# A change to a kernel

A Trainium2 kernel in raw Bass. Each change is traced through the code before it is run; then its result is given, and at the end why.

## The inputs

From the reference program:

~~~python
D_MODEL = 1024
BATCH = 1
SEQ = 256
DEPTH = 1
MIX_WIDTH = D_MODEL
HEAD_DIM = 64
ATTN_WIDTH = MIX_WIDTH // 2
N_Q_HEADS = ATTN_WIDTH // HEAD_DIM
N_KV_HEADS = 2
KV_GROUP = N_Q_HEADS // N_KV_HEADS
KV_WIDTH = N_KV_HEADS * HEAD_DIM
WINDOW = 128
ATTN_BLOCK = 128
LRU_WIDTH = MIX_WIDTH - ATTN_WIDTH
LRU_BLOCKS = 8
LRU_BLOCK_W = LRU_WIDTH // LRU_BLOCKS
CONV_WIDTH = 4
LRU_C = 8.0
IN_SPLITS = [ATTN_WIDTH, ATTN_WIDTH + KV_WIDTH, ATTN_WIDTH + 2 * KV_WIDTH, ATTN_WIDTH + 2 * KV_WIDTH + LRU_WIDTH]
IN_COLS = ATTN_WIDTH + 2 * KV_WIDTH + 2 * LRU_WIDTH
N_EXPERTS = 32
TOP_K = 4
D_EXPERT = D_MODEL
SWIGLU_LIMIT = 7.0
SWIGLU_ALPHA = 1.702
MOE_BLOCK = 256
EPS = 1e-6
DEPTH_2 = 2
GRID_W = 64
ROPE_THETA = 10000.0
Q_BLOCK = 128
MLA_HEADS = 8
MLA_Q_LORA = 256
MLA_KV_LORA = 128
MLA_NOPE = 64
MLA_ROPE = 32
MLA_V = 64
MLA_QK = MLA_NOPE + MLA_ROPE
GQA_HEADS = 8
GQA_KV_HEADS = 2
GQA_HEAD_DIM = 64
POOL_WINDOWS = (2, 4, 8, 16)
POOL_GROUPS = 4
POOL_GROUP = 128
CONV_W = 3
def setup_inputs(seed=0):
    out = dict(first_inputs(seed))
    for name, value in second_inputs(seed + 1).items():
        if name != "x":
            out[name + "_2"] = value
    return out
def setup_inputs(seed=0):
    import zlib
    import numpy as np
    out = dict(_drawn_inputs(seed))
    spreads = {}
    factors = {'b_rg_a': 8.0,
     'b_rg_x': 8.0,
     'sinks': 8.0,
     'b_router': 3.63,
     'b_gu': 6.686,
     'b_down': 8.0,
     'mla_q_norm_g_2': 6.686,
     'mla_q_head_g_2': 7.095,
     'mla_k_head_g_2': 6.75,
     'gqa_q_head_g_2': 8.0,
     'gqa_k_head_g_2': 8.0,
     'ffn_conv_b_2': 5.591}
    for name, (base, spread) in spreads.items():
        noise = np.random.default_rng([zlib.crc32(name.encode()), seed]).standard_normal(out[name].shape)
        drawn = base * np.exp(spread * noise) if base else spread * noise
        out[name] = __import__('jax').numpy.asarray(drawn.astype(out[name].dtype))
    for name, factor in factors.items():
        out[name] = (out[name] * factor).astype(out[name].dtype)
    return out
~~~

## The kernel

This version passes the check below. Parts that the changes do not touch are left out, as marked.

~~~python
from contextlib import ExitStack
import numpy as np
import concourse.bass as bass
from concourse import mybir
F32 = mybir.dt.float32
F32R = mybir.dt.float32r
I32 = mybir.dt.int32
U32 = mybir.dt.uint32
ALU = mybir.AluOpType
ACT = mybir.ActivationFunctionType
AX = mybir.AxisListType
P = 128
T = 256
TT = T // P
D = 1024
DT = D // P
EPS = 1e-6
HD = 64
NH = 8
# ... lines 20 to 22 left out
MQ = 96
# ... lines 24 to 26 left out
PAD = 8
# ... lines 28 to 34 left out
NI, NG, NB, NW = 4, 16, 6, 26
BR = (2, 1, 0)
FIRST = ("w_gq1", "w_po0", "w_gkv", "w_po1")
HEAP = 21600
UNIT = 2048
DN_K = UNIT // T
# ... lines 41 to 47 stand in the diff
    def __init__(self, sem, per=0):
        self.sem, self.per = sem, per
    def at(self, count, run=None):
        return count if run is None else run * self.per + count
class Chain:
    def __init__(self, eng, raised, run=None):
        self.eng, self.raised, self.run, self.n = eng, raised, run, 0
    def mark(self, ins):
        self.n += 1
        ins.then_inc(self.raised.sem, 1)
    def settle(self):
        self.eng.wait_ge(self.raised.sem, self.raised.at(self.n, self.run))
    def step(self, ins):
        self.mark(ins)
        self.settle()
class Fills:
    def __init__(self, order, nbanks, first=0):
        self.order = [(x[0], x[1], x[2] if len(x) > 2 else first + n % nbanks) for n, x in enumerate(order)]
        self.index = {name: n for n, (name, _, _) in enumerate(self.order)}
        self.count = {"act": 0, "dve": 0}
        self.drain, self.prior, last = [], [], {}
        for n, (_, who, bank) in enumerate(self.order):
# ... lines 70 to 75 left out
    def full(self, name):
        return self.index[name] + 1
    def before(self, name):
        n = self.prior[self.index[name]]
        return None if n is None else self.drain[n]
# ... lines 81 to 118 left out
def constants():
# ... lines 120 to 128 left out
    parts["slots"] = np.tile(np.arange(T, dtype=float), (P, 1))
    parts["experts"] = np.tile(np.arange(NE, dtype=float), (P, 1))
    def rope(rot):
        rows = T // 64
# ... lines 133 to 163 left out
def build(nc, dram, out, stop=None):
# ... lines 165 to 173 left out
    with ctx:
# ... lines 175 to 183 left out
        h_hi, h_lo = sb("h_hi", [P, DT, T], F32R), sb("h_lo", [P, DT, T], F32R)
# ... lines 185 to 190 left out
        def const(name, n=None):
            o, w = CAT[name]
            return consts[:, o:o + (n or w)]
# ... lines 194 to 196 left out
        def v2(name, i=None):
            o, w = V2[name]
            return vec2[:, o:o + w] if i is None else vec2[:, o + i:o + i + 1]
# ... lines 200 to 255 left out
        sq = take(DT, T)
# ... lines 257 to 289 left out
        first = [("ss1", "dve"), ("bg", "act"), ("ad0", "act"), ("at0", "dve"), ("xr0", "act"), ("xr1", "act"), ("xg0", "act"),
# ... lines 291 to 360 left out
        L = {}
# ... lines 362 to 365 left out
        L["sq"], L["rs"], L["mk"] = tail(NH, T), tail(NH, T), tail(NH, T)
        L["stat"], L["rq"] = tail(3, 8), tail(4, 2 * NH)
        xgain = L["mk"]
# ... lines 369 to 374 left out
        L["cq"], L["ckv"], L["krope"] = take(2, T), take(T), take(T)
        L["gq"], L["gk"], L["gv"] = take(4, T), take(2, T), take(TT, P)
        L["pool"] = take(4, T + 2 * PAD)
        L["sumA"], L["sumB"] = take(T + 2 * PAD), take(T + 2 * PAD)
        L["mq"], L["mv"] = take(NH, T), take(TT, 512)
# ... lines 380 to 386 stand in the diff
        merged_hi, merged_lo = f_hi[:, 12:20, :], f_lo[:, 0:8, :]
        L["p"] = L["rs"].rearrange("p a b -> p (a b)")[:, 0:3 * 512].rearrange("p (a b) -> p a b", a=3)
        L["pT"] = L["sq"].rearrange("p a b -> p (a b)").rearrange("p (a b) -> p a b", a=4)
        L["h"] = L["mq"]
        summed = L["sq"], L["mk"]
        h_full = L["mk"]
        ff_t = L["rs"][:, 4:8, :]
        conv_t = L["mk"]
        silu_t = L["sq"]
        up_t = [L["sq"][:, 4:6, :], L["sq"][:, 6:8, :]]
        heads = [f"m{h}" for h in range(NH)] + [f"g{h}" for h in range(NH)]
        order = [("ss1", "dve"), ("cq", "dve"), ("ckv", "dve"), ("gq0", "dve"), ("gq1", "dve"), ("po0", "act"),
# ... lines 399 to 408 stand in the diff
            if i < 2 * NH:
                order.append((f"s_{att[i]}", "act"))
            if 2 <= i < 2 * NH + 2:
                order.append((f"t_{att[i - 2]}", "act"))
            if i < 4:
                order.append((f"ga{i + 8}", "act"))
            if i >= 4 and i % 2 == 0:
                order.append((f"o_{att[i - 4]}", "dve"))
        order += [(f"br{2 * h + r}{b}", "dve") for h in range(2) for b in BR for r in range(2)]
        order += [(f"wo{i}", "dve") for i in range(4)] + [("ss2", "dve")]
        order += [(f"up{f}", "dve") for f in range(FT)] + [(f"dn{i}", "dve", b) for i, b in enumerate(DOWN_BANKS)]
        LF = Fills(order, 8)
        assert len({LF.bank(x) for x in ("dn0", "dn1", "dn2", "dn3", "up20", "up21")}) == 6
        assert LF.bank("ss1") != LF.bank("dn3") and LF.bank("cq") not in [LF.bank(f"dn{i}") for i in (1, 2, 3)]
        lay_full = signal("lay_full", len(order))
        lay_drained = {"act": signal("lay_drained_act", LF.count["act"]),
                       "dve": signal("lay_drained_dve", LF.count["dve"])}
        l_dchain = signal("layer_dve_chain", LCH["dve"])
        l_pchain = signal("layer_pool_chain", LCH["pool"])
# ... lines 428 to 434 stand in the diff
            "hfull": 2, "hhi": 16, "whi": NW + FT + 10, "wlo": NW + FT + 10, "wused": 8, "fhi": FT, "flo": FT}.items()}
        def unit(n):
            if n < FT:
                src = piece(lay_stream, f"up{n // 2}", 8, 2)[:, :, :, P * (n % 2):P * (n % 2 + 1)]
                name, src = f"up{n // 2}", src.rearrange("p k g n -> p (k g) n")
            else:
                i, c = divmod(n - FT, 3)
# ... lines 442 to 446 left out
            if before < 2:
                free = (lay_full, LF.full("wo3"))
            elif before < FT:
                free = (lay_full, LF.full(f"up{before}"))
# ... lines 451 to 454 left out
        def early_unit(n):
            name, rows = (FIRST[n], DT) if n < NI else (f"ga{n - NI}", DT) if n < NG else (f"br{BR[(n - NG) % 3]}{(n - NG) // 3}", 4) if n < NG + NB else \
                (f"wo{n - NG - NB}", DT)
            hi, lo = (x[:, n % 2, :].rearrange("p (a b) -> p a b", a=rows) for x in (w_hi, w_lo))
            return name, piece(lay_stream, name, rows)[:, :, 0:hi.shape[2]], hi, lo
# ... lines 460 to 473 left out
        def partners(eng, pairs, half, first, last, done):
            for dst, src in pairs:
                for lo in range(first, last, 2 * half):
                    for a, b in ((lo, lo + half), (lo + half, lo)):
                        eng.dma_start(dst[a:a + half], src[b:b + half]).then_inc(done.sem, 16)
# ... lines 479 to 657 left out
        def _(pe):
# ... lines 659 to 683 left out
            product(b[:, 0:T], lambda k: const("ones"), lambda k: sq[:, k, :], DT).then_inc(mix_full.sem, 1)
# ... lines 685 to 754 left out
            product(mix("ssl")[:, 0:T], lambda k: const("ones"), lambda k: sq_lru[:, k, :], 4).then_inc(mix_full.sem, 1)
# ... lines 756 to 806 left out
            product(mix("ssa")[:, 0:T], lambda k: const("ones"), lambda k: sq_attn[:, k, :], 4).then_inc(mix_full.sem, 1)
# ... lines 808 to 851 left out
            mm(b[0:1, 64:96], const("ones", 1), chosen[:, 1, :], start=False, stop=True).then_inc(mix_full.sem, 1)
# ... lines 853 to 1074 left out
            for l in range(NL):
                def lay(name):
                    return opened(LF, lay_drained, name, l)
                def arrived(name):
                    pe.wait_ge(*lay_in.here(name, l))
                def tiles(name, w, cols, x, nk=DT, parts=P):
                    b = halves(lay(name), parts)
                    for a in range(2):
                        c = cols + parts * a
                        last = product(b[:, a, :], lambda k: w[:, k, c:c + parts], x, nk)
                    last.then_inc(lay_full.sem, 1)
                def squares(name, ones, x, groups, parts=P):
                    b = halves(lay(name), parts)
                    for a, (o, nk) in enumerate(groups):
                        last = product(b[:, a, :], lambda k: ones, lambda k: x[0:parts, o + k, :], nk)
                    last.then_inc(lay_full.sem, 1)
                def done(sig, n=1):
                    pe.wait_ge(S[sig].sem, S[sig].at(n, l))
                def drained_act(name):
                    pe.wait_ge(lay_drained["act"].sem, lay_drained["act"].at(LF.drain[LF.index[name]][1], l))
                def split_steps(out, w, cols, x, ks, nk):
                    hi, lo = w
                    for k in ks:
                        wh, wl = hi[:, k, cols:cols + P], lo[:, k, cols:cols + P]
                        mm(out, wh, x[0][:, k, :], start=k == 0, stop=False, skip_group_check=True)
# ... lines 1100 to 1106 stand in the diff
                            done("h1", 2 + k // 4)
                        wh, wl = hi[:, k, cols:cols + P], lo[:, k, cols:cols + P]
# ... lines 1109 to 1123 stand in the diff
                ss1 = lay("ss1")
                b = halves(lay("cq"))
                for k in range(DT):
                    done("xg", k + 1)
                    for a in range(2):
                        last = mm(b[:, a, :], w[:, k, P * a:P * (a + 1)], raw(k), start=k == 0 and a == 0, stop=k == DT - 1,
                                  skip_group_check=True)
                    if k == DT - 3:
                        if l == 0:
                            final_squares()
                        done("sq1", 4)
                        done("fold", 1)
                        product(ss1[:, 0:T], lambda k: const("ones"), lambda k: L["sq"][:, (0, 6, 7)[k], :], 3) \
                            .then_inc(lay_full.sem, 1)
                last.then_inc(lay_full.sem, 1)
                b = halves(lay("ckv"))
                product(b[:, 0, :], lambda k: w[:, k, 256:384], raw, DT)
                product(b[64:96, 1, :], lambda k: w[:, k, 384:416], raw, DT).then_inc(lay_full.sem, 1)
# ... lines 1142 to 1144 left out
                by_unit("gq1", 0)
                by_unit("po0", 1)
                arrived("w_gkv")
                w = piece(lay_stream, "w_gkv", 8)
                done("h1")
                b = halves(lay("gv"))
                for a in range(2):
                    last = product(b[:, a, 0:P], lambda k: L["h"][:, k, P * a:P * (a + 1)],
                                   lambda k: w[:, k, 256:384], DT)
                last.then_inc(lay_full.sem, 1)
                by_unit("gk", 2)
                by_unit("po1", 3)
# ... lines 1157 to 1172 stand in the diff
                            last = nc.tensor.transpose(bank[0:parts, T * a + P * t:T * a + P * (t + 1)],
                                                       column(a, t).to_broadcast([P, parts]), ident)
                    last.then_inc(lay_full.sem, 1)
                done("gstd")
                to_rows(lay("rgk"), lambda a, t: L["rq"][:, 3, NH * t + 2 * a:NH * t + 2 * a + 1], P)
                gates(1)
                done("lat")
                arrived("w_uq")
                w = piece(lay_stream, "w_uq", 2)
                for i in range(4):
                    tiles(f"uq{i}", w, 2 * MQ * i, lambda k: L["cq"][:, k, :], 2, MQ)
                arrived("w_ukv")
                w = piece(lay_stream, "w_ukv", 8)
                for i in range(4):
                    b = halves(lay(f"uk{i}"))
                    for a in range(2):
                        last = mm(b[0:HD, a, :], w[:, 2 * i + a, 0:HD], L["ckv"], start=True, stop=True)
                    last.then_inc(lay_full.sem, 1)
                for t in range(TT):
                    b = lay(f"uv{t}")
# ... lines 1193 to 1205 stand in the diff
                for i in range(2):
                    b = halves(lay(f"pl{i}"))
                    for a in range(2):
# ... lines 1209 to 1223 stand in the diff
                        if name[0] == "m":
                            q, k = L["mq"][0:MQ, n, :], L["mk"][0:MQ, n, :]
                        else:
                            r = slice(HD * (n % 2), HD * (n % 2) + HD)
                            q, k = L["gq"][r, n // 2, :], L["gk"][r, n // 4, :]
                        for a in range(2):
                            last = mm(b[:, a, :], q[:, P * a:P * (a + 1)], k, start=True, stop=True)
                        last.then_inc(lay_full.sem, 1)
                    if 2 <= i < 2 * NH + 2:
                        done("pnorm", i - 1)
                        b = lay(f"t_{att[i - 2]}")
# ... lines 1235 to 1239 left out
                        last.then_inc(lay_full.sem, 1)
                    if i < 4:
                        gates(i + 8)
                    if i == 2 * NH:
                        pe.wait_ge(lay_drained["dve"].sem, lay_drained["dve"].at(LF.drain[LF.index["pl1"]][1], l))
# ... lines 1245 to 1252 left out
                    if i >= 4 and i % 2 == 0:
# ... lines 1254 to 1263 left out
                        last.then_inc(lay_full.sem, 1)
                for r in range(2):
                    split_steps(pooled[r][:, 1, :], early_unit(NG)[2:], 2 * P * r + P, (o_hi[2], o_lo[2]), (3,), 4) \
                        .then_inc(lay_full.sem, 1)
                for n in range(1, NB):
# ... lines 1269 to 1273 left out
                    for r in range(2):
# ... lines 1275 to 1277 left out
                        last.then_inc(lay_full.sem, 1)
                for i in range(4):
# ... lines 1280 to 1290 left out
                    last.then_inc(lay_full.sem, 1)
# ... lines 1292 to 1309 left out
                last.then_inc(lay_full.sem, 1)
                plain(b, 0, range(4, DT)).then_inc(lay_full.sem, 1)
                plain(halves(lay("up1")), 1, range(DT)).then_inc(lay_full.sem, 1)
                for f in range(2, FT):
# ... lines 1314 to 1324 left out
                    last.then_inc(lay_full.sem, 1)
                for i in range(4):
                    b = halves(lay(f"dn{i}"))
                    for c in range(3):
# ... lines 1329 to 1340 left out
                        last.then_inc(S["wused"].sem if c < 2 else lay_full.sem, 1)
        @block.scalar
        def _(act):
            f = nc.scalar.activation
            def full(name):
                act.wait_ge(mix_full.sem, MIXFILLS.full(name))
                return psum[MIXFILLS.bank(name)]
# ... lines 1348 to 1359 left out
            f(sq[:, :, :], xT[:, :, :], ACT.Square).then_inc(sq_ready.sem, 1)
# ... lines 1361 to 1398 left out
            f(sq_lru, lru_a, ACT.Square).then_inc(sqm_ready.sem, 1)
# ... lines 1400 to 1411 left out
            def turned(h):
                b = full(f"pt{h}")
                f(pT[:, h % 2, :], b[:, 0:384], ACT.Copy).then_inc(mix_drained["act"].sem, 1)
# ... lines 1415 to 1425 left out
            f(sq_attn, attnT, ACT.Square).then_inc(sqm_ready.sem, 1)
# ... lines 1427 to 1430 left out
            f(bias_pair[:, :, :], bias_raw, ACT.Copy).then_inc(bias_split.sem, 1)
            if stop == "mix":
                return
            for i in range(4):
                dve_drained(f"mo{i}")
                f(sq_x1[:, 2 * i:2 * i + 2, :], xT[:, 2 * i:2 * i + 2, :], ACT.Square).then_inc(sqm_ready.sem, 1)
# ... lines 1437 to 1456 left out
            def next_input(at, u, e):
                act.wait_ge(xT_full.sem, xT_full.at(at, e))
                f(xgT.rearrange("p a b c -> p (a b c)"), psum[0], ACT.Copy).then_inc(xT_ready.sem, u)
            def single(e, at, u):
# ... lines 1461 to 1463 left out
                f(sgT, psum[3][:, 0:T], ACT.Copy).then_inc(sg_ready.sem, u)
# ... lines 1465 to 1467 left out
                f(y_sb, psum[2], ACT.Copy).then_inc(y_ready.sem, u)
            def double(e, at, u):
# ... lines 1470 to 1479 left out
                f(sg_both, psum[3], ACT.Copy).then_inc(sg_ready.sem, 2 * u)
# ... lines 1481 to 1483 left out
                f(y_c, psum[3], ACT.Copy).then_inc(y_ready.sem, u)
                act.wait_ge(y_full.sem, y_full.at(to + u, e))
                f(y_sb, psum[2], ACT.Copy).then_inc(y_ready.sem, u)
# ... lines 1487 to 1493 left out
            f(x_tok, psum[2], ACT.Copy).then_inc(x_ready.sem, R)
            b = full("gT")
            f(gateT[0:NE, :], b[0:NE, 0:T], ACT.Copy).then_inc(mix_drained["act"].sem, 1)
            act.wait_ge(xT_full.sem, R)
            f(xgT.rearrange("p a b c -> p (a b c)"), psum[0], ACT.Copy).then_inc(xT_ready.sem, R)
# ... lines 1499 to 1501 left out
            for i in range(4):
                act.wait_ge(x2_ready.sem, 2 * i + 2)
                f(sq[:, 2 * i:2 * i + 2, :], hT[:, 2 * i:2 * i + 2, :], ACT.Square).then_inc(sq_ready.sem, 1)
# ... lines 1505 to 1508 left out
            for l in range(NL):
                def full(name):
                    act.wait_ge(lay_full.sem, lay_full.at(LF.full(name), l))
                    return psum[LF.bank(name)]
                def own(name):
                    act.wait_ge(lay_drained["act"].sem, lay_drained["act"].at(LF.drain[LF.index[name]][1], l))
# ... lines 1515 to 1518 left out
                def ready(sig, n=1):
                    act.wait_ge(S[sig].sem, S[sig].at(n, l))
                def two(b):
                    return b.rearrange("p (a b) -> p a b", a=2)
                def lead(n):
                    name, src, hi, _ = early_unit(n)
                    act.wait_ge(*lay_in.here(name, l))
                    f(hi, src, ACT.Copy).then_inc(S["whi"].sem, 1)
                def gates(n):
                    o = 8 * (n % 3) + 2 * (n // 3)
                    out_of(f"ga{n}", L["gates"][:, o:o + 2, :], func=ACT.Tanh, scale=0.5)
                    lead(NI + n + 2)
                def out_dve(name):
                    act.wait_ge(lay_drained["dve"].sem, lay_drained["dve"].at(LF.drain[LF.index[name]][1], l))
                ready("vecs")
                lead(0)
                f(L["rs"][:, 1, :], c2, ACT.Sqrt).then_inc(S["std1"].sem, 1)
                ready("var1")
                f(L["rs"][:, 0, :], L["rs"][:, 0, :], ACT.Sqrt).then_inc(S["std1"].sem, 1)
                lead(1)
                out_dve("ckv")
                f(L["sq"][:, 0:2, :], L["cq"], ACT.Square)
                f(L["sq"][:, 2, :], L["ckv"], ACT.Square).then_inc(S["lsq"].sem, 1)
                ready("h1")
                for i in range(2):
                    f(h_hi[:, 4 * i:4 * i + 4, :], L["h"][:, 4 * i:4 * i + 4, :], ACT.Copy).then_inc(S["hhi"].sem, 1)
                full("gq1")
# ... lines 1546 to 1551 stand in the diff
                out_dve("gk")
                f(L["sq"][:, 3:7, :], L["gq"], ACT.Square)
                f(L["gates"][:, 0:2, :], L["gk"], ACT.Square).then_inc(S["gsq"].sem, 1)
                out_of("po1", L["pool"][:, 2:4, PAD:PAD + T])
                lead(5)
                ready("lvar")
                f(L["rs"][:, 0:2, :], L["rs"][:, 0:2, :], ACT.Sqrt).then_inc(S["lstd"].sem, 1)
                ready("gvar")
                f(L["rq"][:, 1, :], L["rq"][:, 1, :], ACT.Sqrt, scale=1.0 / HD)
                f(rgk, rgk, ACT.Sqrt).then_inc(S["gstd"].sem, 1)
                gates(0)
                gates(1)
                for i in range(4):
                    b = two(full(f"uq{i}"))[0:MQ]
                    f(L["mq"][0:MQ, 2 * i:2 * i + 2, :], b, ACT.Identity, scale=v2("q_head", 0)[0:MQ])
                    f(L["sq"][0:MQ, 2 * i:2 * i + 2, :], b, ACT.Square).then_inc(lay_drained["act"].sem, 1)
                own("uq3")
# ... lines 1569 to 1595 stand in the diff
                        b = two(full(f"s_{att[i]}"))
                        ready("nmax", i + 1)
                        scale = two(L["rq"][:, 0 if att[i][0] == "m" else 1, :])[:, :, int(att[i][1])]
                        st = L["stat"][:, i % 3, :]
                        pr = two(L["p"][:, i % 3, :])
                        f(pr[:, 0, :], b[:, 0, :], ACT.Exp, scale=scale[:, 0:1], bias=st[:, 2:3], accum_out=st[:, 4:5])
# ... lines 1602 to 1605 left out
                    if i < 4:
                        gates(i + 8)
                    if i >= 4 and i % 2 == 0:
                        n = int(att[i - 4][1])
                        f(o_hi[0 if att[i - 4][0] == "m" else 1][:, n // 2, :], full(f"o_{att[i - 4]}")[:, 0:T], ACT.Copy) \
# ... lines 1611 to 1623 left out
                for i in range(4):
# ... lines 1625 to 1628 left out
                    f(L["sq"][:, 2 * i:2 * i + 2, :], xT[:, 2 * i:2 * i + 2, :], ACT.Square).then_inc(S["sq2"].sem, 1)
                def leading(n):
# ... lines 1631 to 1633 left out
                    f(hi, src, ACT.Copy).then_inc(S["whi"].sem, 1)
                leading(2)
                ready("var2")
                f(L["rs"][:, 0, :], L["rs"][:, 0, :], ACT.Sqrt).then_inc(S["std2"].sem, 1)
                for i in range(2):
                    ready("hfull", i + 1)
                    f(h_hi[:, 4 * i:4 * i + 4, :], h_full[:, 4 * i:4 * i + 4, :], ACT.Copy).then_inc(S["hhi"].sem, 1)
                leading(3)
                ready("h2", 2)
                for ft in range(FT + 2):
# ... lines 1644 to 1660 left out
                    if ft >= 2:
                        ready("ffact", ft - 1)
                        f(f_hi[:, ft - 2, :], ff_t[:, (ft - 2) % 4, :], ACT.Copy).then_inc(S["fhi"].sem, 1)
                def squared(i):
                    out_dve(f"dn{i}")
                    f(L["sq"][:, 2 * i:2 * i + 2, :], xT[:, 2 * i:2 * i + 2, :], ACT.Square).then_inc(S["sq1"].sem, 1)
# ... lines 1667 to 1673 left out
        def _(dve):
# ... lines 1675 to 1677 left out
            def full(name):
                dve.wait_ge(mix_full.sem, MIXFILLS.full(name))
                return psum[MIXFILLS.bank(name)]
            def taken(ins):
                ins.then_inc(mix_drained["dve"].sem, 1)
            def own(name):
                dve.wait_ge(mix_drained["dve"].sem, MIXFILLS.drain[MIXFILLS.index[name]][1])
# ... lines 1685 to 1726 left out
            for i in range(2):
                dve.wait_ge(conv_base.sem, i + 1)
                for j in range(3):
                    for t in (2 * i, 2 * i + 1):
                        ins = v.scalar_tensor_tensor(out=xc[:, t, :], in0=xr[:, t, j:j + T], scalar=v1("conv_w", 4 * t + j),
# ... lines 1732 to 1774 left out
            def normalized(half):
# ... lines 1776 to 1781 left out
                v.tensor_tensor(probs[:, hs, P:3 * P], probs[:, hs, P:3 * P],
                                stat[:, 5, 1, hs].unsqueeze(2).to_broadcast([P, 4, T]), ALU.mult).then_inc(probs_ready.sem, 1)
# ... lines 1784 to 1786 left out
            for t in range(4):
                ins = v.scalar_tensor_tensor(out=merged[:, 4 + t, :], in0=lru_a[:, t, :], scalar=v1("g_lru", t),
# ... lines 1789 to 1796 left out
            for t in range(4):
                ins = v.scalar_tensor_tensor(out=merged[:, t, :], in0=attnT[:, t, :], scalar=v1("g_attn", t),
# ... lines 1799 to 1805 left out
            def added(i):
                b = full(f"mo{i}")
                for a in range(2):
                    k = 2 * i + a
                    ins = v.scalar_tensor_tensor(out=xT[:, k, :], in0=b[:, T * a:T * (a + 1)],
# ... lines 1811 to 1857 left out
                    ins = v.tensor_scalar(pick[:, t, :], const("slots"), slot[:, t, bass.ds(e, 1)], None, ALU.is_equal)
# ... lines 1859 to 1877 left out
            v.tensor_tensor(gate, gexp, gsum[:, :, 1:2].to_broadcast([P, TT, NE]), ALU.mult).then_inc(gate_ready.sem, 1)
# ... lines 1879 to 1884 left out
            def gate_part(h, u):
                part = slice(T * h, T * (h + 1))
                v.tensor_scalar(act_g[:, part], psum[0][:, part], LIMIT, None, ALU.min).then_inc(g_ready.sem, u)
            def up_part(h, at, u, e):
                part = slice(T * h, T * (h + 1))
# ... lines 1890 to 1899 left out
                v.tensor_tensor(hid[:, part], act_u[:, part], act_s[:, part], ALU.mult).then_inc(hid_ready.sem, u)
# ... lines 1901 to 1968 left out
            for l in range(NL):
                c = Chain(dve, l_dchain, l)
                def full(name):
                    dve.wait_ge(lay_full.sem, lay_full.at(LF.full(name), l))
                    return psum[LF.bank(name)]
                def taken(ins):
                    ins.then_inc(lay_drained["dve"].sem, 1)
                def own(name):
                    dve.wait_ge(lay_drained["dve"].sem, lay_drained["dve"].at(LF.drain[LF.index[name]][1], l))
                def out_act(name):
                    dve.wait_ge(lay_drained["act"].sem, lay_drained["act"].at(LF.drain[LF.index[name]][1], l))
                def ready(sig, n=1):
                    dve.wait_ge(S[sig].sem, S[sig].at(n, l))
                def two(b):
                    return b.rearrange("p (a b) -> p a b", a=2)
                def mean(dst, src, n):
                    return v.tensor_scalar(dst, src, 1.0 / n, EPS, ALU.mult, ALU.add)
                def scaled(dst, g, r, **kw):
                    return v.scalar_tensor_tensor(out=dst, in0=dst, scalar=g, in1=r, op0=ALU.mult, op1=ALU.mult)
                v.tensor_copy(vec2[:, :], vec2_all[:, bass.ds(l, 1), :].rearrange("p a b -> p (a b)")) \
                    .then_inc(S["vecs"].sem, 1)
                def rest_early(n):
                    _, src, hi, lo = early_unit(n)
                    ready("whi", n + 1)
                    v.tensor_tensor(lo, src, hi.bitcast(F32), ALU.subtract).then_inc(S["wlo"].sem, 1)
                ready("vecs")
                r1 = L["rs"][:, 0, :]
                taken(v.scalar_tensor_tensor(out=r1, in0=full("ss1")[:, 0:T], scalar=1.0 / D, in1=c2, op0=ALU.mult,
                                             op1=ALU.mult))
                own("ss1")
# ... lines 1999 to 2002 left out
                c.mark(v.memset(c2, 1.0))
                def by_token(dst, src):
                    n = dst.shape[1]
                    r = L["rs"][0:dst.shape[0], 0, :].unsqueeze(1).to_broadcast([dst.shape[0], n, T])
                    return v.tensor_tensor(dst, src, r, ALU.mult)
                if l == 0:
                    dve.wait_ge(xin_ready.sem, DT)
                taken(by_token(L["cq"], two(full("cq"))))
# ... lines 2011 to 2016 stand in the diff
                for i in range(2):
                    ready("hhi", i + 1)
                    v.tensor_tensor(h_lo[:, 4 * i:4 * i + 4, :], L["h"][:, 4 * i:4 * i + 4, :],
                                    h_hi[:, 4 * i:4 * i + 4, :].bitcast(F32), ALU.subtract).then_inc(S["h1"].sem, 1)
                rest_early(1)
                c.mark(v.tensor_tensor(xT[:, :, :], xT[:, :, :], L["rs"][:, 1, :].unsqueeze(1).to_broadcast([P, DT, T]),
                                       ALU.mult))
                taken(by_token(L["gq"][:, 0:2, :], two(full("gq0"))))
                taken(v.tensor_copy(L["gq"][:, 2:4, :], two(full("gq1"))))
                rest_early(2)
                rest_early(3)
                taken(v.tensor_copy(L["gk"], two(full("gk"))))
                own("gk")
                c.settle()
                rest_early(4)
                b = two(full("sslat"))
                c.mark(mean(L["rs"][:, 0, :], b[:, 0, :], 256))
# ... lines 2034 to 2039 stand in the diff
                    c.mark(scaled(L["cq"][:, k, :], v2("q_norm", k), L["rs"][:, 0, :]))
                scaled(L["ckv"], v2("kv_norm", 0), L["rs"][:, 1, :]).then_inc(S["lat"].sem, 1)
                rq = L["rq"]
                taken(mean(rq[:, 1, :], full("ssgq")[:, 0:2 * NH], HD))
                taken(mean(rgk, full("ssgk")[:, 0:2 * NH].rearrange("p (a b) -> p a b", a=TT)[:, :, 0:4], HD))
                own("ssgk")
                c.mark(v.reciprocal(rq[:, 1, :], rq[:, 1, :]))
                v.reciprocal(rgk, rgk).then_inc(S["gvar"].sem, 1)
                ready("gsq")
                c.mark(v.tensor_scalar(L["gq"], L["gq"], v2("gq_head", 0), None, ALU.mult))
                taken(scaled(L["gk"], v2("gk_head", 0), two(full("rgk"))))
                rest_early(6)
# ... lines 2052 to 2069 stand in the diff
                for i in range(2):
                    b = full(f"pl{i}")
                    for k in (2 * i, 2 * i + 1):
                        c.mark(v.tensor_scalar(o_hi[2][:, k, :], b[:, T * (k % 2):T * (k % 2 + 1)], v2("pool_scale", k), None,
                                               ALU.mult))
                c.settle()
                for i in range(2):
                    b = full(f"pl{i}")
                    for k in (2 * i, 2 * i + 1):
                        ins = v.scalar_tensor_tensor(out=o_lo[2][:, k, :], in0=b[:, T * (k % 2):T * (k % 2 + 1)],
                                                     scalar=v2("pool_scale", k), in1=o_hi[2][:, k, :].bitcast(F32),
                                                     op0=ALU.mult, op1=ALU.subtract)
                        if k % 2:
# ... lines 2083 to 2088 stand in the diff
                rest_early(11)
                c.settle()
                own("pl1")
# ... lines 2092 to 2103 stand in the diff
                        b = full(f"s_{att[i]}")
                        scale = two(rq[:, 0 if att[i][0] == "m" else 1, :])[:, :, int(att[i][1])]
                        st = L["stat"][:, i % 3, :]
                        c.step(v.tensor_reduce(st[:, 0:2], two(b), AX.X, ALU.max))
                        v.scalar_tensor_tensor(out=st[:, 2:4], in0=st[:, 0:2], scalar=-1.0, in1=scale, op0=ALU.mult,
                                               op1=ALU.mult).then_inc(S["nmax"].sem, 1)
                    if 1 <= i <= 2 * NH:
# ... lines 2111 to 2113 left out
                        pr = two(L["p"][:, (i - 1) % 3, :])
                        v.tensor_tensor(pr, pr, st[:, 6:8].unsqueeze(2).to_broadcast([P, 2, T]), ALU.mult) \
                            .then_inc(S["pnorm"].sem, 1)
                    if i < 4 or i == 2 * NH + 1:
                        rest_early(13 + min(i, 4))
                    if i >= 5 and i % 2:
                        name = att[i - 5]
                        br, k = 0 if name[0] == "m" else 1, int(name[1]) // 2
# ... lines 2122 to 2138 stand in the diff
                        for i in (2 * h, 2 * h + 1):
                            o = 4 * (i % 2)
                            acc, tmp = summed[h][:, o:o + 2, :], summed[h][:, o + 2:o + 4, :]
                            g = L["gates"][:, 8 * br + 2 * i:8 * br + 2 * i + 2, :]
                            taken(v.scalar_tensor_tensor(out=tmp if j else acc, in0=g, scalar=1.0, in1=two(full(f"br{i}{br}")),
                                                         op0=ALU.add, op1=ALU.mult))
                            own(f"br{i}{br}")
# ... lines 2146 to 2157 left out
                for i in range(4):
# ... lines 2159 to 2161 left out
                    for k in (2 * i, 2 * i + 1):
                        v.tensor_scalar(xgain2[:, k, :], xT[:, k, :], v2("ffn_norm", k), None, ALU.mult).then_inc(S["xg"].sem, 1)
# ... lines 2164 to 2175 left out
                for i in range(2):
                    v.tensor_tensor(h_full[:, 4 * i:4 * i + 4, :], xgain2[:, 4 * i:4 * i + 4, :],
                                    r1.unsqueeze(1).to_broadcast([P, 4, T]), ALU.mult).then_inc(S["hfull"].sem, 1)
                for i in range(2):
                    ready("hhi", 2 + NH + 4 + i + 1)
                    v.tensor_tensor(h_lo[:, 4 * i:4 * i + 4, :], h_full[:, 4 * i:4 * i + 4, :],
                                    h_hi[:, 4 * i:4 * i + 4, :].bitcast(F32), ALU.subtract).then_inc(S["h2"].sem, 1)
                rest(3)
                for ft in range(FT + 2):
                    if ft < FT:
# ... lines 2186 to 2193 left out
                        for tap in (0, 2):
                            for g in range(2):
                                dst = conv_t[:, 2 * (ft % 4) + g, :]
                                to, src = (slice(1, T), slice(0, T - 1)) if tap == 0 else (slice(0, T - 1), slice(1, T))
                                ins = v.scalar_tensor_tensor(out=dst[:, to], in0=b[:, g, src],
# ... lines 2199 to 2237 left out
        def _(pool):
# ... lines 2239 to 2242 left out
            for l in range(NL):
# ... lines 2244 to 2259 left out
                ones = const("ones", PAD).unsqueeze(1).to_broadcast([P, 4, PAD])
# ... lines 2261 to 2265 left out
                for i, w in enumerate(POOLS):
# ... lines 2267 to 2278 left out
                    ins = g.tensor_tensor(x[:, PAD:PAD + T], dst[:, 0:T], x[:, PAD:PAD + T], ALU.subtract)
                    if i == 3:
                        ins.then_inc(S["mixed"].sem, 1)
# ... lines 2282 to 2288 left out
def kernel(**inputs):
# ... lines 2290 to 2302 left out
    def rows(v, reps):
        v = np.concatenate([v] * reps)[:P]
        return np.concatenate([v, v[:P - len(v)]])[:, None]
    layers = []
    for l in range(NL):
        y = {k: v[l] for k, v in x.items() if k.endswith("_2")}
        two = {
# ... lines 2310 to 2337 left out
~~~

## The check

Each version is built for the chip and then run in the instruction-level simulator with its race detector on. The run must end, and the outputs must be finite and agree with the reference within bounds. A version can fail by a data race, a semaphore race, a deadlock, NaN or inf, wrong values, a read of memory that it has not written, or a refusal by the build. The simulator fills memory that was never written with NaN and refuses most reads of bytes that still belong to an earlier tile.

## Change 1, to the kernel above

~~~diff
--- before.py
+++ after.py
@@ -41,7 +41,7 @@
 GU = 4
 SPLIT = 2 * DT * T + 4 * UNIT + 2 * FT * T
 STOP = None
-LCH = {"dve": 130, "pool": 23}
+LCH = {"dve": 132, "pool": 23}
 ROUNDS = 4
 CLASSES = ((64, 1), (96, 2), (160, 3), (256, 4))
 class Signal:
@@ -380,7 +380,8 @@
         L["gates"] = take(24, T)
         turned_at = [take(4, T) for _ in range(3)][0:2]
         turned_g = L["gates"][:, 20:24, :], L["gates"][:, 14:16, :]
-        turned_k = L["rs"]
+        kr_own, kr_other = L["rs"][:, 6, :], L["rs"][:, 7, :]
+        k_gain = L["rq"][:, 3, NH - 1:NH]
         rgk = L["rq"][:, 3, :].rearrange("p (a b) -> p a b", a=TT)[:, :, 0:4]
         o_hi = [h_hi[:, 0:4, :], h_hi[:, 4:8, :], f_hi[:, 4:8, :]]
         o_lo = [h_lo[:, 0:4, :], h_lo[:, 4:8, :], f_hi[:, 8:12, :]]
@@ -399,10 +400,9 @@
                  ("gv", "act"), ("gk", "dve"), ("po1", "act"), ("sslat", "dve"), ("ssgq", "dve"),
                  ("ssgk", "dve"), ("ga0", "act"), ("rgk", "dve"), ("ga1", "act")]
         order += [(f"uq{i}", "act") for i in range(4)] + [(f"uk{i}", "act") for i in range(4)]
-        order += [("uv0", "act"), ("uv1", "act"), ("ssq", "dve"), ("ssk", "dve"), ("ga2", "act")]
-        order += [(f"rk{i}", "dve") for i in range(4)]
-        order += [("pl0", "dve"), ("pl1", "dve")] + [(f"ga{n}", "act") for n in range(3, 7)]
-        order += [("ga7", "act")]
+        order += [("uv0", "act"), ("uv1", "act"), ("ssq", "dve"), ("ga2", "act"), ("ssk", "dve"), ("ga3", "act")]
+        order += [("pl0", "dve"), ("pl1", "dve"), ("ga4", "act")] + [(f"rk{i}", "dve") for i in range(4)]
+        order += [(f"ga{n}", "act") for n in range(5, 8)]
         att = heads[NH:] + heads[:NH]
         DOWN_BANKS = (2, 3, 4, 5)
         for i in range(2 * NH + 3):
@@ -428,7 +428,7 @@
         S = {name: signal(f"l_{name}", per) for name, per in {
             "vecs": 1, "sq1": 4, "var1": 1, "std1": 2, "xg": 2 * DT, "h1": 7, "lsq": 1, "lvar": 1, "lstd": 1, "lat": 1,
             "gsq": 1, "gvar": 1, "gstd": 1, "rope_g": 1, "qvar": 1, "qstd": 1,
-            "ksq": 1, "kvar": 1, "kstd": 1, "rope_m": 3, "krope": 1, "mixed": 1,
+            "ksq": 1, "kvar": 1, "kstd": 1, "rope_m": 2, "krope": 1, "krows": 1, "rope_k": 1, "mixed": 1,
             "swapped_g": 8 * 16, "swapped_q": 4 * 16, "swapped_k": 2 * 16,
             "nmax": 2 * NH, "fold": 2, "pnorm": 2 * NH, "merged": 4, "sq2": 4, "var2": 1, "std2": 1,
             "h2": 2, "vals": FT, "conv": FT, "silu": FT, "ffact": FT,
@@ -1100,7 +1100,7 @@
                         mm(out, wh, x[1][:, k, :], start=False, stop=False, skip_group_check=True)
                         last = mm(out, wl, x[0][:, k, :], start=False, stop=k == nk - 1, skip_group_check=True)
                     return last
-                def split_tile(out, w, cols, x, nk, first=False):
+                def split_tile(out, w, cols, x, nk, first=False, beside=None):
                     hi, lo = w
                     for k in range(nk):
                         if first and k % 4 == 0:
@@ -1109,15 +1109,17 @@
                         mm(out, wh, x[0][:, k, :], start=k == 0, stop=False)
                         mm(out, wh, x[1][:, k, :], start=False, stop=False)
                         last = mm(out, wl, x[0][:, k, :], start=False, stop=k == nk - 1)
+                        if beside is not None:
+                            beside(cols // P * nk + k)
                     return last
-                def by_unit(name, n):
+                def by_unit(name, n, beside=None):
                     done("wlo", n + 1)
                     b = halves(lay(name))
                     for a in range(2):
-                        last = split_tile(b[:, a, :], early_unit(n)[2:], P * a, (h_hi, h_lo), DT, n == 0 and a == 0)
+                        last = split_tile(b[:, a, :], early_unit(n)[2:], P * a, (h_hi, h_lo), DT, n == 0 and a == 0, beside)
                     last.then_inc(lay_full.sem, 1)
-                def gates(n):
-                    by_unit(f"ga{n}", NI + n)
+                def gates(n, beside=None):
+                    by_unit(f"ga{n}", NI + n, beside)
                 raw = lambda k: xgain[:, k, :]
                 arrived("w_lat")
                 w = piece(lay_stream, "w_lat", 8)
@@ -1157,16 +1159,23 @@
                 done("lsq")
                 squares("sslat", const("ones"), L["sq"], [(0, 2), (2, 1)])
                 done("gsq")
-                def by_query(name, slots, rows, sums, n):
+                def by_query(b, slots, rows, sums, n, j):
+                    t, i = divmod(j, slots)
+                    o = NH * t + n * i
+                    last = mm(b[:, o:o + n], rows(i)[:, P * t:P * (t + 1)], sums, start=True, stop=True)
+                    if j == TT * slots - 1:
+                        last.then_inc(lay_full.sem, 1)
+                ssgq, ssgk = lay("ssgq"), lay("ssgk")
+                by_pair = const("pair").rearrange("p (a b) -> p a b", a=2)[:, :, 0]
+                def grouped_squares(j):
+                    if j < 8:
+                        by_query(ssgq, 4, lambda i: L["sq"][:, 3 + i, :], by_pair, 2, j)
+                    elif j < 12:
+                        by_query(ssgk, 2, lambda i: L["gates"][:, i, :], by_pair, 2, j - 8)
+                def latent_squares(name):
                     b = lay(name)
-                    for t in range(TT):
-                        for i in range(slots):
-                            o = NH * t + n * i
-                            last = mm(b[:, o:o + n], rows(i)[:, P * t:P * (t + 1)], sums, start=True, stop=True)
-                    last.then_inc(lay_full.sem, 1)
-                by_query("ssgq", 4, lambda i: L["sq"][:, 3 + i, :], const("pair").rearrange("p (a b) -> p a b", a=2)[:, :, 0], 2)
-                by_query("ssgk", 2, lambda i: L["gates"][:, i, :], const("pair").rearrange("p (a b) -> p a b", a=2)[:, :, 0], 2)
-                gates(0)
+                    return lambda j: by_query(b, NH, lambda i: L["sq"][0:MQ, i, :], const("ones", 1)[0:MQ, :], 1, j)
+                gates(0, grouped_squares)
                 def to_rows(bank, column, parts):
                     for a in range(2):
                         for t in range(TT):
@@ -1193,13 +1202,9 @@
                     mm(b[:, :].rearrange("p (a b) -> p a b", a=NH), L["ckv"][:, P * t:P * (t + 1)], w[:, :, HD:P],
                        start=True, stop=True).then_inc(lay_full.sem, 1)
                 drained_act("uq3")
-                by_query("ssq", NH, lambda i: L["sq"][0:MQ, i, :], const("ones", 1)[0:MQ, :], 1)
+                gates(2, latent_squares("ssq"))
                 done("ksq")
-                by_query("ssk", NH, lambda i: L["sq"][0:MQ, i, :], const("ones", 1)[0:MQ, :], 1)
-                gates(2)
-                done("kstd")
-                for i in range(4):
-                    to_rows(lay(f"rk{i}"), lambda a, t: L["rq"][:, 2, NH * t + 2 * i + a:NH * t + 2 * i + a + 1], MQ)
+                gates(3, latent_squares("ssk"))
                 arrived("pool_w")
                 done("mixed")
                 w = piece(lay_stream, "pool_w", 4)
@@ -1209,15 +1214,18 @@
                         last = mm(b[:, a, :], w[:, 2 * i + a, :], L["pool"][:, 2 * i + a, PAD:PAD + T],
                                   start=True, stop=True)
                     last.then_inc(lay_full.sem, 1)
-                for n in range(3, 7):
+                gates(4)
+                done("kstd")
+                for i in range(4):
+                    to_rows(lay(f"rk{i}"), lambda a, t: L["rq"][:, 2, NH * t + 2 * i + a:NH * t + 2 * i + a + 1], MQ)
+                for n in range(5, 8):
                     gates(n)
-                gates(7)
                 for i in range(2 * NH + 3):
                     if i < 2 * NH:
                         if i == 0:
                             done("rope_g")
                         if i == NH:
-                            done("rope_m", 3)
+                            done("rope_m", 2)
                         name = att[i]
                         n = int(name[1])
                         b = halves(lay(f"s_{name}"))
@@ -1546,6 +1554,8 @@
                 lead(2)
                 out_of("po0", L["pool"][:, 0:2, PAD:PAD + T])
                 lead(3)
+                ready("krope")
+                partners(act, [(kr_other, kr_own)], 16, HD, MQ, S["swapped_k"])
                 out_of("gv", L["gv"], lambda b: two(b)[:, :, 0:P])
                 full("gk")
                 lead(4)
@@ -1569,27 +1579,26 @@
                 partners(act, [(turned_at[n], L["mq"][:, 4 * n:4 * n + 4, :]) for n in range(2)], 16, 64, MQ, S["swapped_q"])
                 for i in range(4):
                     out_of(f"uk{i}", L["mk"][0:HD, 2 * i:2 * i + 2, :], lambda b: two(b)[0:HD])
-                f(L["mk"][64:96, :, :], L["krope"][64:96, :].unsqueeze(1).to_broadcast([32, NH, T]), ACT.Copy) \
-                    .then_inc(S["krope"].sem, 1)
+                ready("rope_k")
+                f(L["mk"][64:96, :, :], kr_own[64:96, :].unsqueeze(1).to_broadcast([32, NH, T]), ACT.Copy) \
+                    .then_inc(S["krows"].sem, 1)
                 for t in range(TT):
                     out_of(f"uv{t}", L["mv"][:, t, :], lambda b: b)
                 full("ssq")
-                ready("krope")
+                f(L["sq"][64:96, :, :], L["krope"][64:96, :].unsqueeze(1).to_broadcast([32, NH, T]), ACT.Square)
                 own("uk3")
-                f(L["sq"][0:MQ], L["mk"][0:MQ], ACT.Square).then_inc(S["ksq"].sem, 1)
+                f(L["sq"][0:HD], L["mk"][0:HD], ACT.Square).then_inc(S["ksq"].sem, 1)
                 out_dve("rgk")
                 partners(act, ((turned_g[0], L["gq"]), (turned_g[1], L["gk"])), HD // 2, 0, P, S["swapped_g"])
+                gates(2)
                 ready("qvar")
                 f(L["rq"][:, 0, :], L["rq"][:, 0, :], ACT.Sqrt, scale=1.0 / MQ).then_inc(S["qstd"].sem, 1)
                 ready("kvar")
                 f(L["rq"][:, 2, :], L["rq"][:, 2, :], ACT.Sqrt).then_inc(S["kstd"].sem, 1)
-                gates(2)
                 gates(3)
                 gates(4)
                 gates(5)
                 gates(6)
-                out_dve("rk3")
-                partners(act, [(turned_k, L["mk"])], 16, 64, MQ, S["swapped_k"])
                 gates(7)
                 for i in range(2 * NH + 3):
                     if i < 2 * NH:
@@ -2011,6 +2020,11 @@
                 b = two(full("ckv"))
                 c.mark(by_token(L["ckv"].unsqueeze(1), b[:, 0:1, :]))
                 taken(v.tensor_tensor(L["krope"][64:96, :], b[64:96, 1, :], L["rs"][64:96, 0, :], ALU.mult))
+                own("ckv")
+                v.tensor_scalar(kr_own[64:96, :], L["krope"][64:96, :], v2("k_head", 0)[64:96], None, ALU.mult) \
+                    .then_inc(S["krope"].sem, 1)
+                c.mark(v.tensor_copy(k_gain[0:HD, :], v2("k_head", 0)[0:HD]))
+                c.mark(v.memset(k_gain[64:96, :], 1.0))
                 v.tensor_tensor(L["h"], xgain, r1.unsqueeze(1).to_broadcast([P, DT, T]), ALU.mult).then_inc(S["h1"].sem, 1)
                 rest_early(0)
                 ready("h1")
@@ -2034,6 +2048,12 @@
                 taken(mean(L["rs"][:, 1, :], b[:, 1, :], 128))
                 own("sslat")
                 v.reciprocal(L["rs"][:, 0:2, :], L["rs"][:, 0:2, :]).then_inc(S["lvar"].sem, 1)
+                ready("swapped_k", 2 * 16)
+                c.mark(v.tensor_tensor(kr_own[64:96, :], kr_own[64:96, :], const("cos_m")[64:96], ALU.mult))
+                c.mark(v.tensor_tensor(kr_other[64:96, :], kr_other[64:96, :], const("sin_m")[64:96], ALU.mult))
+                c.settle()
+                v.tensor_tensor(kr_own[64:96, :], kr_own[64:96, :], kr_other[64:96, :], ALU.add) \
+                    .then_inc(S["rope_k"].sem, 1)
                 rest_early(5)
                 ready("lstd")
                 for k in range(2):
@@ -2052,18 +2072,13 @@
                 taken(mean(rq[:, 0, :], full("ssq")[:, 0:2 * NH], MQ))
                 own("ssq")
                 v.reciprocal(rq[:, 0, :], rq[:, 0, :]).then_inc(S["qvar"].sem, 1)
+                rest_early(7)
                 taken(mean(rq[:, 2, :], full("ssk")[:, 0:2 * NH], MQ))
                 own("ssk")
                 v.reciprocal(rq[:, 2, :], rq[:, 2, :]).then_inc(S["kvar"].sem, 1)
-                rest_early(7)
                 rest_early(8)
-                for i in range(4):
-                    k = L["mk"][0:MQ, 2 * i:2 * i + 2, :]
-                    taken(scaled(k, v2("k_head", 0)[0:MQ], two(full(f"rk{i}"))[0:MQ]))
-                rest_early(9)
-                rest_early(10)
                 rot = slice(HD, MQ)
-                mq, mk = L["mq"][rot], L["mk"][rot]
+                mq = L["mq"][rot]
                 def by_angle(table, x):
                     n = x.shape[1]
                     c.mark(v.tensor_tensor(x, x, table.unsqueeze(1).to_broadcast([x.shape[0], n, T]), ALU.mult))
@@ -2083,6 +2098,20 @@
                             taken(ins)
                         else:
                             c.mark(ins)
+                ready("swapped_q", 4 * 16)
+                by_angle(const("cos_m")[rot], mq)
+                for n in range(2):
+                    by_angle(const("sin_m")[rot], turned_at[n][rot])
+                c.settle()
+                for n in range(2):
+                    part = mq[:, 4 * n:4 * n + 4, :]
+                    v.tensor_tensor(part, part, turned_at[n][rot], ALU.add).then_inc(S["rope_m"].sem, 1)
+                rest_early(9)
+                ready("krows")
+                for i in range(4):
+                    k = L["mk"][0:MQ, 2 * i:2 * i + 2, :]
+                    taken(scaled(k, k_gain[0:MQ, :], two(full(f"rk{i}"))[0:MQ]))
+                rest_early(10)
                 ready("swapped_g", 8 * 16)
                 for table, x in (("sin_g", turned_g[0]), ("sin_g", turned_g[1]), ("cos_g", L["gq"]), ("cos_g", L["gk"])):
                     by_angle(const(table), x)
@@ -2092,12 +2121,9 @@
                 c.mark(v.tensor_tensor(L["gq"], L["gq"], turned_g[0], ALU.add))
                 v.tensor_tensor(L["gk"], L["gk"], turned_g[1], ALU.add).then_inc(S["rope_g"].sem, 1)
                 rest_early(12)
-                ready("swapped_k", 2 * 16)
-                by_angle(const("sin_m")[rot], turned_k[rot])
-                by_angle(const("cos_m")[rot], mk)
-                c.settle()
-                v.tensor_tensor(mk, mk, turned_k[rot], ALU.add).then_inc(S["rope_m"].sem, 1)
-                ready("rope_m", 1)
+                own("rk3")
+                ready("rope_m", 2)
+                ready("rope_g")
                 ready("qstd")
                 for i in range(2 * NH + 4):
                     if i < 2 * NH:
@@ -2122,17 +2148,6 @@
                         b = full(f"o_{name}")
                         ready("hhi", 2 + (i - 3) // 2)
                         taken(v.tensor_tensor(o_lo[br][:, k, :], b[:, 0:T], o_hi[br][:, k, :].bitcast(F32), ALU.subtract))
-                    if i == 0:
-                        ready("swapped_q", 4 * 16)
-                        by_angle(const("cos_m")[rot], mq)
-                        for n in range(2):
-                            by_angle(const("sin_m")[rot], turned_at[n][rot])
-                    elif i == 1:
-                        for n in range(2):
-                            part = mq[:, 4 * n:4 * n + 4, :]
-                            v.tensor_tensor(part, part, turned_at[n][rot], ALU.add).then_inc(S["rope_m"].sem, 1)
-                    elif i == 2:
-                        ready("rope_m", 3)
                 out_act("ga11")
                 for h in range(2):
                     for j, br in enumerate(BR):
~~~

### Trace

1. The diff, in order.
   - `LCH["dve"]` goes from 130 to 132.
   - `turned_k` becomes `kr_own` and `kr_other` (`rs` rows 6 and 7), and `k_gain` is `rq` row 3 column 7.
   - The fill order becomes ssq, ga2, ssk, ga3, pl0, pl1, ga4, rk0..rk3, ga5..ga7.
   - `rope_m` has 2 per run; `krows` and `rope_k` are new.
   - `split_tile`, `by_unit` and `gates` take `beside`.
   - `by_query` issues one matmul per call, and the ssgq/ssgk and ssq/ssk sums run beside gates 0, 2 and 3.
   - PE's rk fills move behind `gates(4)`.
   - ScalarE: the swap of the k rotary rows moves early, on `kr_own`; `mk[64:96]` comes from it; the squares split in two; `gates(2)` moves up.
   - VectorE: rotary k is computed before normalization; q rotation and rk scaling move.

2. The chain constant. Added marks are the copy into `k_gain`, its memset, the cos product and the sin product: 4. Removed are two `by_angle` calls (`turned_k`, `mk`): 2. The q products keep 3 marks. 130 + 4 - 2 = 132, which agrees.

3. Do the new buffers overlap live ones? `L["p"]` is the first 3*512 = 1536 words of `rs`, which is rows 0 to 5 of 256, so rows 6 and 7 are free of it. `ff_t` is rows 4 to 7, used late in the layer. `rgk` takes columns 0..3 and 8..11 of `rq` row 3, and `k_gain` is column 7. The `tail` placement against earlier phases is left out, so layer 0 is not settled there by a printed line.

4. Who writes `kr_own` and `kr_other` before each read? VectorE writes `kr_own[64:96]` after `own("ckv")` and raises `krope`. ScalarE waits `ready("krope")` and issues `partners` for `lo = 64`: two transfers, 64..79 from 80..95 and back, 32 counts in all. VectorE waits `ready("swapped_k", 2 * 16)`, the full count that the Trainium skill's DMA page asks for, before it multiplies in place. `c.settle()` precedes the addition, and `rope_k` precedes the copy into `mk[64:96]`. This chain is closed.

5. Is the arithmetic the same? The old order was norm, gain, rotation. The reciprocal root is one number per token and head, so it commutes with the rotation. The gain is applied to rows 64..95 before rotation, and `k_gain` is 1.0 there and `k_head` on rows 0..63. The squares use `L["krope"]` without gain for 64..95 and `mk[0:HD]` below, which is the old sum. Values agree.

6. Does a wait close a cycle? `gates(2)` needs `wlo` 7 from `rest_early(6)`, which stands before `full("ssq")`. `gates(3)` needs `wlo` 8, `rest_early(7)`, with `whi` 8 from ScalarE's `gates(1)`. `gates(4)` needs `rest_early(8)`, whose `whi` 9 comes from ScalarE's `gates(2)`, now ahead of `ready("qvar")`. `gates(5)` needs `rest_early(9)`, behind `swapped_q`, and `whi` 10 from `gates(3)`. No cycle appears. `rope_m` rises twice and is awaited at 2.

7. Do the interleaved sums raise `lay_full` in the order of the fill list? `beside(cols // P * nk + k)` with `cols` 0 or 128 and `nk` 8 gives j = 0..15. For gate 0, `grouped_squares` ends ssgq at j = 7 (2*4 - 1) and ssgk at local j = 3, which is call 11. Calls 12 to 15 do nothing. Both increments come before ga0's, as the list has ssgq, ssgk, ga0.

8. For gate 2, `latent_squares("ssq")` has `slots` = 8, so `if j == TT * slots - 1` is met at j = 15, the very last call. In that trip `split_tile` issues `last = mm(out, wl, ...)` for k = 7, then `beside(15)`, which issues the ssq matmul into column 8 + 7 = 15 and attaches its increment there. Then `return last` hands back the gate's matmul, not the ssq one, and `last.then_inc(lay_full.sem, 1)` in `by_unit` is attached to it. In the instruction stream the gate's increment is therefore one matmul ahead of ssq's.

9. Which increment does the ssq consumer see? Let ssq have index n; `full` gives n + 1 for ssq and n + 2 for ga2. Before trip 15 the count is n. The TensorE page of the Trainium skill states that matmuls start and complete in program order. So ga2's last matmul makes it n + 1, and only the next matmul, ssq's column 15, makes it n + 2. The wait for ssq at n + 1 is satisfied by ga2's increment.

10. Does another wait cover the missing matmul? VectorE reads directly: `taken(mean(rq[:, 0, :], full("ssq")[:, 0:2 * NH], MQ))`, columns 0 to 15, column 15 included. Its earlier line `rest_early(6)` waits only on `whi` 7. Nothing before it waits for n + 2. So the read of the ssq bank is not ordered after the write of column 15, and TensorE may be writing that bank in the same cycles, the collision that the PSUM page warns of.

11. ScalarE has the same hole: after `full("ssq")` it writes `L["sq"][64:96, :, :]` while the last ssq matmul reads `L["sq"][0:MQ, 7, 128:256]`. Its first wait for n + 2 is in `gates(2)`, later. Gate 3 repeats it with ssk: list order ssk, ga3; increment order ga3, ssk; VectorE reads `full("ssk")` one matmul early.

12. Could it surface as something else first? The increments of `lay_full` all come from TensorE in program order, so no wait is ambiguous. The count is met, so nothing hangs. A stale column 15 could carry old bits or NaN, but the unordered pair of accesses exists on every schedule. The unseen `tail` placement remains only a possibility beside it.

13. Weighing: the chain count, the rotary reordering, the new buffers' handshakes and the unit waits close. The swapped increments of ssq/ga2 and ssk/ga3 do not. The forecast is a data race, on the ssq bank or on `L["sq"]`, in the first layer.

Verdict before the run: it fails with a data race (chance of passing: 5 in 100).

### Result

The version failed with a data race.

~~~text
PsumBankConflict: PSUM bank conflict (core 0): DVE READ(bank1) and the earlier PE WRITE(bank1) both use PSUM bank 1, partitions 0-31, and nothing orders them: the earlier instruction is PE instruction #3569 and engine DVE is only synchronized with PE instructions through #3568.
Prior Instruction I-2728 :  PE Matmult out=[dt.float32@bank1_set+15:[[512, 128], [1, 1]]] in=[dt.float32@consts_sb_set+128:[[3232, 96], [1, 1]], dt.float32@heap_set+17280:[[21600, 96], [1, 128]]] start_tensor_calc=True stop_tensor_calc=True tile_size=(128, 128) tile_position=(0, 0)  update:S[lay_full]++1
Current Instruction I-11400 : DVE TensorScalarPtr wait:S[lay_full]>=26 out=[dt.float32@heap_set+21528:[[21600, 128], [1, 16]]] in=[dt.float32@bank1_set:[[512, 128], [1, 16]], 0.010416666666666666, 0.000001] op0=AluOpType.mult reverse0=False op1=AluOpType.add reverse1=False apply_transpose=False is_tensor_scalar_addr=False is_scalar_tensor_tensor=False is_tensor_tensor_scan=False negate_second_output=False  update:S[lay_drained_dve]++1
~~~

## Trying a fix

Steps 8 and 9 found it: the prior PE write to bank1 column 15 is ssq's last matmul, whose increment follows ga2's, so DVE's wait `lay_full>=26` passes after #3568, before #3569. `beside` must precede the gate's final matmul; one move mends ssq and ssk.

~~~diff
--- before.py
+++ after.py
@@ -1109,7 +1109,7 @@
                         mm(out, wh, x[0][:, k, :], start=k == 0, stop=False)
                         mm(out, wh, x[1][:, k, :], start=False, stop=False)
-                        last = mm(out, wl, x[0][:, k, :], start=False, stop=k == nk - 1)
                         if beside is not None:
                             beside(cols // P * nk + k)
+                        last = mm(out, wl, x[0][:, k, :], start=False, stop=k == nk - 1)
                     return last
                 def by_unit(name, n, beside=None):
~~~

At j = 15 the ssq or ssk matmul now raises `lay_full` before the gate's last matmul does, so both pairs follow the fill order and each consumer waits for column 15. The sums and the gate use different banks, so splitting the three products should not disturb accumulation, and no count changes. The risk left is a fault that the first race hid, in the reused `rs` rows or the moved rotary work; the printed waits there close. Chance of passing: 87 in 100.

The patched version passed the check.

The run confirms that the swapped increments were the fault and that nothing printed behind them fails the check; the patched version was not run on a chip. The patch cures the fault, adds no wait and keeps the sums beside the gates.

## Why change 1 failed

A consumer waits for a count that `full` takes from a fill's place in `order`, so TensorE has to raise `lay_full` in that order. Before the change `by_query` issued a whole fill, its increment included, before `gates(2)` began.

A chip would be exposed too: nothing makes the read wait for the last column, and the Trainium skill's PSUM page says that a TensorE write and a VectorE read of one bank and quadrant at once raise an error and return wrong data. How often the two would meet there was not measured.

The trace in hindsight. The forecast was right. Steps 8 to 10 decided it, and they hold.

Step 11's ssk/ga3 pair and ScalarE's write of `L["sq"][64:96, :, :]` have the same cause. The failing run stopped before showing either, and the patched version's move of `beside` removes both. Step 3 left the `tail` placement to unprinted lines. The patched version keeps those buffers and passes the simulator, which settles that doubt for the check.

To carry over. When matmuls of one fill are interleaved into another fill's loop, both raise the same counting semaphore and consumers take their counts from a list of the fills, check each trip that attaches an increment: the fill listed first must attach its increment to an instruction issued before the one that carries the other's.
